# A change to a kernel

A Trainium2 kernel in raw Bass. Each change is traced through the code before it is run; then its result is given, and at the end why.

## The inputs

From the reference program:

~~~python
D_MODEL = 1024
BATCH = 1
SEQ = 256
DEPTH = 2
EPS = 1e-6
GLA_HEADS = 4
GLA_DK = 128
GLA_DV = 256
GLA_GATE_RANK = 16
GLA_GATE_TAU = 16.0
GLA_CHUNK = 64
GLA_PROJ = GLA_HEADS * (2 * GLA_DK + 2 * GLA_DV) + GLA_GATE_RANK
SWA_HEADS = 16
SWA_KV_HEADS = 4
SWA_GROUP = SWA_HEADS // SWA_KV_HEADS
SWA_HEAD_DIM = 64
SWA_WINDOW = 128
SWA_BLOCK = 128
ROT_DIM = SWA_HEAD_DIM // 4
ROPE_THETA = 500000.0
PEER_HEADS = 8
PEER_N_KEYS = 128
PEER_EXPERTS = PEER_N_KEYS * PEER_N_KEYS
PEER_TOPK = 16
PEER_QDIM = 256
PEER_BLOCK = 128
DEPTH_2 = 1
RET_HEADS = 4
RET_DK = 256
RET_DV = 256
RET_CHUNK = 128
MLA_HEADS = 8
MLA_NOPE = 128
MLA_ROPE = 64
MLA_V = 128
MLA_Q_LORA = 384
MLA_KV_LORA = 256
ATTN_BLOCK = 128
ROPE_THETA_2 = 10000.0
N_GROUPS = 4
EXPERTS_PER_GROUP = 8
TOP_K = 2
D_EXPERT = 256
RET_QK_W = RET_HEADS * RET_DK
RET_V_W = RET_HEADS * RET_DV
MLA_V_W = MLA_HEADS * MLA_V
IN_W = sum(SPLITS)
_drawn_inputs = setup_inputs
def setup_inputs(seed=0):
    out = dict(first_inputs(seed))
    for name, value in second_inputs(seed + 1).items():
        if name != "x":
            out[name + "_2"] = value
    return out
def setup_inputs(seed=0):
    import zlib
    import numpy as np
    out = dict(_drawn_inputs(seed))
    spreads = {}
    factors = {'norm_g': 3.077,
     'gla_b_g2': 3.75,
     'gla_norm_g': 5.56,
     'kv_mod_b': 4.792,
     'kv_norm_g': 8.0,
     'swa_sinks': 6.986,
     'norm1_2': 7.397,
     'norm2_2': 4.484,
     'q_norm_2': 8.0,
     'kv_norm_2': 8.0,
     'b_grp_2': 8.0,
     'b_exp_2': 6.089,
     'final_norm_2': 2.844}
    for name, (base, spread) in spreads.items():
        noise = np.random.default_rng([zlib.crc32(name.encode()), seed]).standard_normal(out[name].shape)
        drawn = base * np.exp(spread * noise) if base else spread * noise
        out[name] = __import__('jax').numpy.asarray(drawn.astype(out[name].dtype))
    for name, factor in factors.items():
        out[name] = (out[name] * factor).astype(out[name].dtype)
    return out
~~~

## The kernel

This version passes the check below. Parts that the changes do not touch are left out, as marked.

~~~python
from contextlib import ExitStack
import numpy as np
import concourse.bass as bass
from concourse import mybir
F32 = mybir.dt.float32
F32R = mybir.dt.float32r
I32 = mybir.dt.int32
U32 = mybir.dt.uint32
ALU = mybir.AluOpType
ACT = mybir.ActivationFunctionType
AX = mybir.AxisListType
P = 128
D = 1024
T = 256
DC = D // P
TT = T // P
# ... lines 17 to 20 left out
SH, SKV, SHD = 16, 4, 64
PH, NK, TOPK = 8, 128, 16
# ... lines 23 to 26 left out
NE = NG * EG
HG = 4
NEG = -1.0e30
# ... lines 30 to 40 stand in the diff
V_FIRST = 16
N_V = NK
V_ROWS = 3 * NK // 2
# ... lines 44 to 49 left out
MODS_DOWN = ((56, 88), (104, 136))
MODS_UP = (((40, 56), (88, 104)), ((136, 152),))
UP_ROWS = 16
UP_FROM = tuple(NK - 2 * UP_ROWS * len(segs) for segs in MODS_UP)
UP_DONE = tuple(UP_ROWS * sum(len(segs) for segs in MODS_UP[:l]) for l in range(3))
MODS_MOE = (152, 160)
BLOCKS = TT * 2
STEPS = NE + BLOCKS - 1
# ... lines 58 to 60 left out
SPLIT = [(name, k) for name, first, last in
# ... lines 62 to 75 left out
N_SLOTS = sum(n for _, n in STREAM)
# ... lines 77 to 85 left out
def offsets(table):
    at, out = 0, {}
# ... lines 88 to 109 left out
def shape_constants():
# ... lines 111 to 115 left out
    c["iota"] = np.tile(r, (P, 1))
# ... lines 117 to 154 left out
        for jb, lo in ((0, 0), (1, P)):
# ... lines 156 to 158 left out
    c["slots"] = np.tile(np.arange(BLOCKS * P), (P, 1))
# ... lines 160 to 163 left out
def block_program(nc, stream, vecs, xin, pos, wg2, subk, consts, consts_g, consts_s, consts2, consts_e, out):
    ctx = ExitStack()
    with ctx:
        def sb(name, shape, dt=F32):
            return ctx.enter_context(nc.sbuf_tensor(name, shape, dt))
        ring_all = sb("ring", [P, RING, CH])
        ring = [ring_all[:, i, :] for i in range(RING)]
        xT = sb("xT", [P, DC, T])
        hT = sb("hT", [P, DC, T])
        modv = sb("modv", [P, 160])
# ... lines 174 to 180 left out
        rs = sb("rs", [P, T])
        mean = sb("mean", [P, 4, T])
        route = mean[:, 0:3, :]
# ... lines 184 to 192 stand in the diff
        ARENA = NK * T
        N_LOADS = 5
        ROUTE_TILE = 56
        arena_at = nc.sbuf_base
        arena = sb("arena", [P, ARENA])
        def rounded(name, at, n):
            return nc.alloc_sbuf_tensor_at(name, [P, n], F32R, offset=arena_at + 4 * at)[:, :]
        bank = [ctx.enter_context(nc.psum_tensor(f"bank{i}", [P, 512], F32)) for i in range(8)]
        root = bank[6][:, T:2 * T]
        def V(name):
            return vec[:, VO[name][0]:VO[name][1]]
        def C(name):
            return cst[:, CO[name][0]:CO[name][1]]
        ident, ones, iota = C("ident"), C("ones"), C("iota")
        one_col = C("cols")[:, 4:5]
# ... lines 208 to 219 left out
        def sem(name):
            if name not in sems:
                sems[name] = ctx.enter_context(nc.semaphore(name))
            return sems[name]
        counts = {}
        def signal(name):
            counts[name] = counts.get(name, 0) + 1
            return sem(name)
        def signalled(name):
            return counts[name]
# ... lines 230 to 239 left out
        def head_rows(h, heads):
            per = heads // DC
# ... lines 242 to 245 left out
        ring_free = sem("ring_free")
        up_landed = [sem(f"up_landed{i}") for i in range(2)]
# ... lines 248 to 265 left out
        G, R, A, S, M, E, B, G2 = (Bag() for _ in range(8))
# ... lines 267 to 305 left out
        W = arena[:, 0:NK * T].rearrange("p (i t) -> p i t", i=NK)
# ... lines 307 to 315 left out
        S.k = ph(4 * T).rearrange("p (c t) -> p c t", c=4)
        S.v = ph(TT * 512).rearrange("p (a n) -> p a n", a=2)
        S.q = ph(8 * T).rearrange("p (c t) -> p c t", c=8)
        S.tmp = ph(T)
        S.cst = ph(NCS)
        S.h = ph(8 * T).rearrange("p (c t) -> p c t", c=8)
        S.mask, S.perm = S.cst[:, 0:384], S.cst[:, 384:384 + P]
# ... lines 323 to 365 left out
        E.upto, E.before = rope_c[:, 0:NE], rope_c[:, NE:2 * NE]
# ... lines 367 to 371 left out
        E.row = rope_s[:, 180:180 + STEPS]
        E.steps = rs[:, 0:5 * 36].bitcast(I32).rearrange("p (r s) -> p r s", r=5)
        UP_ROW, DOWN_ROW, BLOCK_NO, SLOT_AT, GATE_AT = range(5)
        E.slots = mean[:, 1:4, :].rearrange("p a t -> p (a t)")[:, CEO["slots"][0]:CEO["slots"][1]]
# ... lines 376 to 378 left out
        E.first = rounded("e_first", 18 * CH, CH).rearrange("p (a s) -> p a s", a=2)
        E.sort = rounded("e_sort", 19 * CH, CH).rearrange("p (a s) -> p a s", a=2)
        E.back = a_parts[:, :, :, :].rearrange("p x a t -> p (x a) t")
# ... lines 382 to 409 left out
        def v_used(sp, n, c, it=0):
# ... lines 411 to 426 left out
        def mod_parts(seg):
            if seg == MODS_GLA:
                return [arena[:, 2 * CH + i * P:2 * CH + (i + 1) * P] for i in range(24)]
            if seg == MODS_MOE:
                return [arena[:, ARENA - 3 * CH + i * P:ARENA - 3 * CH + (i + 1) * P] for i in range(8)]
            return [hT[:, 4 + i, 0:P] for i in range(4)]
        def first_buffer(i):
            return arena[:, 5 * CH + (i % 2) * CH:5 * CH + (i % 2 + 1) * CH]
        def first_part(i):
            return arena[:, 7 * CH + i * P:7 * CH + (i + 1) * P]
# ... lines 437 to 443 stand in the diff
            def slots(it, lo, hi):
                for k in range(lo, hi):
                    s = (at + k) % RING
                    sp.wait_ge(ring_free, it * RING + (at + k + 1))
                    sp.dma_start(ring[s][:, :], stream[it * RING + (main_row(at) + k)]).then_inc(landed[s], 16)
# ... lines 449 to 468 stand in the diff
                if RING <= i < RING + FIRST_MODS:
                    m = i - RING
                    if m in DIRECT_MODS:
                        sp.wait_ge(sem("first_direct"), DIRECT_MODS.index(m) + 1)
                    else:
                        sp.wait_ge(sem("first_product"), SUMMED_MODS.index(m) + 1)
# ... lines 475 to 477 left out
            def loads(first, last):
                whole = (last - first) // RING
                row = main_row(first)
                with sp.Fori(0, whole) as r:
                    for s in range(RING):
                        slot_ = (first + s) % RING
# ... lines 484 to 487 left out
            def mod_load(seg, m):
                j = mod_number(m)
                if m >= seg[0] + 2:
                    sp.wait_ge(sem("mod_made"), j - 1)
                sp.dma_start(mod_buffers(seg)[j % 2], stream[mod_row(m)]).then_inc(mod_landed[j % 2], 16)
            def loads_with_mods(first, last, seg, m, at):
                for i in range(first, last):
                    load(i)
                    for _ in range(at.count(i)):
                        mod_load(seg, m)
                        m += 1
                return m
# ... lines 500 to 514 stand in the diff
                for c in range(V_FIRST, V_FIRST + DRING):
                    if c % DRING < DRING - RING:
                        sp.wait_ge(sem(f"{n}_gated"), RING * (c % DRING + 1))
                    else:
                        v_used(sp, n, c - DRING)
                    v_load(c)
# ... lines 521 to 537 left out
            at = [8, 10, 14, gla + 1] + [gla + 2 + 3 * i // 2 for i in range(14)] + [gla + 27] * 6
# ... lines 539 to 570 left out
            row = step_row(UP_ROW, 1)
            for u in (2, 3):
                up_load(u, bass.ds(row, 4))
            row = step_row(UP_ROW, 2)
# ... lines 575 to 579 left out
            for p in range(3, STEPS):
                row = step_row(UP_ROW, p)
# ... lines 582 to 584 left out
                row = step_row(DOWN_ROW, p - 1)
# ... lines 586 to 589 left out
            row = step_row(DOWN_ROW, STEPS - 1)
# ... lines 591 to 817 left out
        def peer_pe(pe, l):
# ... lines 819 to 822 left out
            for a in range(TT):
                for h in range(PH):
# ... lines 825 to 829 left out
                    for half in range(2):
                        mm = pe.matmul(t[:, half * NK:(half + 1) * NK], R.q[:, 2 * h + half, a * P:(a + 1) * P],
                                       R.subk[:, half, :], start=True, stop=True)
# ... lines 833 to 835 left out
            up_pe(pe, l, 0, ROUTE_TILE)
            pe.wait_ge(sem(f"{n}_picked"), TT)
            for a in range(TT):
# ... lines 839 to 881 stand in the diff
                        w = w_parts[half % HALVES]
                        for q in range(4):
                            ws = slice(q * P, (q + 1) * P)
                            for i, (wp, hp) in enumerate(((0, 0), (0, 1), (1, 0))):
                                mm = pe.matmul(bank[k][:, 0:T], w[:, wp, ws], h_parts[:, hp, 4 * j + q, :],
                                               start=(j == 0 and q == 0 and i == 0),
                                               stop=(j == 1 and q == 3 and i == 2))
                                if j == 0 and q == 0 and i == 0:
                                    mm.then_inc(ring_free, 1)
                        mm.then_inc(sem(f"{n}_half_free"), 1)
                    if rows is not None and k % 2:
                        i = k // 2
                        pe.wait_ge(sem("up_made"), it * 2 + (UP_DONE[l] + UP_ROWS * rows + i + 1))
                        column(pe, bank[7][:, bass.ds(it * 2 + (UP_ROWS * rows + i), 1)], up_part(i)).then_inc(sem("up_column"), 1)
# ... lines 896 to 901 stand in the diff
                          start=False, stop=False, skip_group_check=True)
            with pe.Fori(0, NK // 16) as it:
                for k in range(16):
                    for e in range(2):
                        half = 2 * k + e
                        pe.wait_ge(sem(f"{n}_low"), it * 32 + (2 * NK + half + 1))
# ... lines 908 to 940 left out
        def attention_pe(pe, n, heads, vcols, vtok):
            def turned(h):
# ... lines 943 to 961 left out
        def swa_pe(pe):
# ... lines 963 to 981 left out
            def scores(h, t):
                c, rows = h // 2, slice((h % 2) * SHD, (h % 2 + 1) * SHD)
# ... lines 984 to 1345 left out
        def peer_act(act, l):
            n = f"p{l}"
            evict_split(act, evictions(act, f"peer{l}_q", f"{n}_q", lambda j: R.q[:, j, :], 16))
            base = MO[f"peer{l}_u"][0]
            def high(i_k, count, landing, table):
                slot_ = (table + i_k) % RING
                act.wait_ge(landed[slot_], landing)
                for j in range(2):
                    half = 2 * i_k + j
# ... lines 1355 to 1363 stand in the diff
                for h in range(PH):
                    copy_act(act, R.s[:, a, 2 * h:2 * h + 2, :], f"{n}_s{a}{h}",
                             lambda t: t[:, 0:2 * NK].rearrange("p (g n) -> p g n", g=2))
# ... lines 1367 to 1400 stand in the diff
                for j in range(2):
                    half = 2 * k + j
                    act.wait_ge(sem(f"{n}_parts_free"), it * 32 + (half + 1))
# ... lines 1404 to 1410 stand in the diff
                               ACT.Copy).then_inc(sem(f"{n}_ahigh"), 1)
            for k in range(16):
                down_high(k)
            with act.Fori(0, NK // 16 - 1) as it:
# ... lines 1415 to 1435 left out
        def attention_copies_act(act, n, heads, split):
            def out(h):
                act.wait_ge(full_sem(f"{n}_o{h}"), filled(f"{n}_o{h}"))
                rows, c = head_rows(h, heads)
# ... lines 1440 to 1463 left out
        def mix_act(act):
# ... lines 1465 to 1486 left out
            at = work.index(next(of for of in work if of[0] == ("gate_r", 0)))
            first, second = work[at][1], work[at + 1][1]
# ... lines 1489 to 1533 left out
            def high(u):
                act.wait_ge(sem(f"v_landed{u % RAWS}"), V_LANDED[0] + 16 * (u // RAWS + 1))
                if u >= PARTED:
                    act.wait_ge(sem("e_half"), u - PARTED + 1)
                for s in (slice(0, 2), slice(2, 4)):
                    act.activation(E.hl[u % PARTED][:, 0, s, :], E.raw[:, u % RAWS, s, :], ACT.Copy).then_inc(sem("e_high"), 1)
# ... lines 1540 to 1635 left out
            dve.tensor_tensor(t, r, r, ALU.mult).then_inc(signal("dve_step"), 1)
            dve.wait_ge(sem("dve_step"), signalled("dve_step"))
            dve.scalar_tensor_tensor(t, t, -0.5, m, ALU.mult, ALU.mult).then_inc(signal("dve_step"), 1)
            dve.wait_ge(sem("dve_step"), signalled("dve_step"))
            dve.scalar_tensor_tensor(r if out is None else out, t, 1.5, r, ALU.add, ALU.mult).then_inc(signal("dve_step"), 1)
            dve.wait_ge(sem("dve_step"), signalled("dve_step"))
# ... lines 1642 to 1654 left out
            dve.tensor_scalar(w, mean[:, 0, :], EPS, None, ALU.mult).then_inc(signal("dve_step"), 1)
            dve.wait_ge(sem("dve_step"), signalled("dve_step"))
# ... lines 1657 to 1664 left out
            dve.wait_ge(sem("dve_step"), signalled("dve_step"))
# ... lines 1666 to 1670 left out
                dve.tensor_copy(h_parts[:, 0, cs, :], src[:, cs, :]).then_inc(signal("dve_step"), 1)
                dve.wait_ge(sem("dve_step"), signalled("dve_step"))
# ... lines 1673 to 1677 left out
            dve.tensor_copy(h_parts[:, 0, 0:4, :], A.o[:, 0:4, :]).then_inc(signal("dve_step"), 1)
            dve.wait_ge(sem("dve_step"), signalled("dve_step"))
# ... lines 1680 to 1705 left out
                dve.tensor_scalar(tmp, r, lim, step, op, ALU.mult).then_inc(signal("dve_step"), 1)
                dve.wait_ge(sem("dve_step"), signalled("dve_step"))
                dve.tensor_tensor(r, r, tmp, ALU.add).then_inc(signal("dve_step"), 1)
                dve.wait_ge(sem("dve_step"), signalled("dve_step"))
            dve.tensor_scalar(r, r, PI_IN, -PI_IN, ALU.min, ALU.max).then_inc(signal("dve_step"), 1)
            dve.wait_ge(sem("dve_step"), signalled("dve_step"))
# ... lines 1712 to 1726 left out
                    dve.tensor_tensor(buf[:, 0:w], buf[:, 0:w], buf[:, w:2 * w], ALU.add).then_inc(signal("dve_step"), 1)
                    dve.wait_ge(sem("dve_step"), signalled("dve_step"))
# ... lines 1729 to 1732 left out
            dve.tensor_tensor(modv[:, 0:FIRST_MODS], t[:, 0:FIRST_MODS], V("mod_b")[:, 0:FIRST_MODS], ALU.add).then_inc(free_sem("mod"), 1)
# ... lines 1734 to 1738 left out
            dve.tensor_tensor(modv[:, at], tile_of(f"mods{g}")[:, 0:8], V("mod_b")[:, at], ALU.add).then_inc(free_sem(f"mods{g}"), 1)
# ... lines 1740 to 1744 left out
            dve.tensor_copy(ang, posi).then_inc(signal("dve_step"), 1)
            dve.wait_ge(sem("dve_step"), signalled("dve_step"))
            dve.tensor_scalar(ang, ang, inv, None, ALU.mult).then_inc(signal("dve_step"), 1)
            dve.wait_ge(sem("dve_step"), signalled("dve_step"))
            dve.tensor_scalar(k.bitcast(I32), ang, 1.0 / TWO_PI, None, ALU.mult).then_inc(signal("dve_step"), 1)
            dve.wait_ge(sem("dve_step"), signalled("dve_step"))
            dve.tensor_copy(kf, k.bitcast(I32)).then_inc(signal("dve_step"), 1)
            dve.wait_ge(sem("dve_step"), signalled("dve_step"))
            for c in (C1, C2, C3):
                dve.scalar_tensor_tensor(ang, kf, -c, ang, ALU.mult, ALU.add).then_inc(signal("dve_step"), 1)
                dve.wait_ge(sem("dve_step"), signalled("dve_step"))
            wrap(dve, ang, kf)
            dve.tensor_scalar(rope_s[:, :], ang, 1.0, None, ALU.mult).then_inc(signal("dve_step"), 1)
            dve.wait_ge(sem("dve_step"), signalled("dve_step"))
            dve.tensor_scalar(rope_c[:, :], ang, TWO_PI / 4, None, ALU.add).then_inc(signal("dve_step"), 1)
            dve.wait_ge(sem("dve_step"), signalled("dve_step"))
# ... lines 1761 to 1763 left out
            dve.tensor_scalar(rope_s[:, :], rope_s[:, :], sign, None, ALU.mult).then_inc(signal("dve_step"), 1)
            dve.wait_ge(sem("dve_step"), signalled("dve_step"))
        def gains_dve(dve, which):
            for i, g, at in which:
                dve.scalar_tensor_tensor(gain[:, i, :], modv[:, at:at + 8], 1.0, V(g), ALU.add, ALU.mult).then_inc(signal("dve_step"), 1)
            dve.wait_ge(sem("dve_step"), signalled("dve_step"))
        def exp_dve(dve, dst, x, tmp, tmp2):
            k = tmp.bitcast(I32)
            dve.tensor_scalar(k, x, 1.0 / LN2, None, ALU.mult).then_inc(signal("dve_step"), 1)
            dve.wait_ge(sem("dve_step"), signalled("dve_step"))
            dve.tensor_copy(tmp2, k).then_inc(signal("dve_step"), 1)
            dve.wait_ge(sem("dve_step"), signalled("dve_step"))
            dve.scalar_tensor_tensor(x, tmp2, -LN2_HI, x, ALU.mult, ALU.add).then_inc(signal("dve_step"), 1)
# ... lines 1777 to 1793 left out
        def gla_dve(dve):
# ... lines 1795 to 1838 left out
            for n in range(NCH - 1):
                for h in range(GH):
# ... lines 1841 to 1845 left out
                    else:
                        ins = dve.scalar_tensor_tensor(new, G.st[:, h, n % 2, :], G.dec[:, h, n:n + 1], t[:, 0:GDV],
# ... lines 1848 to 1852 left out
            for h in range(GH):
                dve.wait_ge(sem("g_sq"), h + 1)
                ins = dve.tensor_tensor(G.o[:, 2 * h:2 * h + 2, :], bank[4 + h][:, :].rearrange("p (e t) -> p e t", e=2),
# ... lines 1856 to 1874 left out
                    dve.tensor_tensor(G.o[:, 2 * h:2 * h + 2, :], G.o[:, 2 * h:2 * h + 2, :],
                                      r[:, h % 2:h % 2 + 1, :].broadcast_to([P, 2, T]), ALU.mult).then_inc(signal("g_y"), 1)
            for g in (3, 4):
# ... lines 1878 to 1910 stand in the diff
            values_p = bank[7][:, TOPK:TOPK + 256].rearrange("p (g k) -> p g k", g=16)
            parts_dve(dve, n, f"{l}b")
            for j in range(2, 16):
                split_lows(dve, f"peer{l}_q", j)
            dve.tensor_copy(iota16, iota[:, 0:TOPK]).then_inc(signal("dve_step"), 1)
            dve.wait_ge(sem("dve_step"), signalled("dve_step"))
            for a in range(TT):
# ... lines 1918 to 2008 left out
                dve.tensor_tensor(w3, w3,
                                            R.sum[:, 8:16].unsqueeze(2).broadcast_to([P, PH, TOPK]), ALU.mult).then_inc(signal(f"{n}_picked"), 1)
                dve.wait_ge(sem(f"{n}_picked"), signalled(f"{n}_picked"))
            for a in range(TT):
                dve.wait_ge(sem("turned"), TT * l + a + 1)
# ... lines 2014 to 2057 stand in the diff
                    dve.wait_ge(sem(f"{n}_high"), it * 32 + (2 * NK + half + 1))
                    w = d_parts[half % DHALVES]
                    dve.tensor_tensor(w[:, 1, :], v_slot(l, k)[:, j * 512:(j + 1) * 512],
                                      w[:, 0, :].bitcast(F32), ALU.subtract).then_inc(sem(f"{n}_low"), 1)
                dve.wait_ge(sem(f"{n}_ahigh"), it * 16 + (k + 1))
                dve.tensor_tensor(a_parts[:, k % 2, 1, :], W[:, bass.ds(it * 16 + k, 1), :].rearrange("p i t -> p (i t)"),
                                  a_parts[:, k % 2, 0, :].bitcast(F32), ALU.subtract).then_inc(sem(f"{n}_gated"), 1)
# ... lines 2065 to 2072 left out
            lo, hi = MODS_DOWN[l]
# ... lines 2074 to 2261 left out
        def moe_dve(dve):
# ... lines 2263 to 2301 left out
            def step(ins):
                ins.then_inc(signal("dve_step"), 1)
                dve.wait_ge(sem("dve_step"), signalled("dve_step"))
# ... lines 2305 to 2372 left out
            def low(u):
                for i, s in enumerate((slice(0, 2), slice(2, 4))):
                    dve.wait_ge(sem("e_high"), 2 * u + i + 1)
                    ins = dve.tensor_tensor(E.hl[u % PARTED][:, 1, s, :], E.raw[:, u % RAWS, s, :],
                                            E.hl[u % PARTED][:, 0, s, :].bitcast(F32), ALU.subtract)
                ins.then_inc(sem("e_low"), 1)
            def hidden(p):
                at = dve.value_load(E.steps[0:1, GATE_AT, p:p + 1], min_val=0, max_val=BLOCKS * NE - 1)
# ... lines 2381 to 2406 left out
            def y_low(c):
                cs = slice(c * P, (c + 1) * P)
                dve.wait_ge(sem("e_yhigh"), c + 1)
                dve.tensor_tensor(E.yp[1][:, :, cs], E.y[:, :, cs], E.yp[0][:, :, cs].bitcast(F32), ALU.subtract).then_inc(sem("e_ylow"), 1)
# ... lines 2411 to 2413 left out
            for c in range(DC):
                if c + 3 < DC:
                    y_low(c + 3)
# ... lines 2417 to 2442 stand in the diff
            c2_b = cact[:, 8:16].unsqueeze(2).broadcast_to([P, DC, P])
            for lo, hi, c in ((0, 2, c_b), (2, 8, c2_b if l else c_b)):
                with pool.Fori(0, hi - lo) as it:
                    for i in range(4):
                        j = j0 + 4 * lo + i
                        mod_pool(pool, seg, i, j, c, it)
        def moe_pool(pool):
            for a in range(TT):
                for h in range(2):
                    tile, ds = f"e_xt{a}{h}", slice(h * 512, (h + 1) * 512)
# ... lines 2453 to 2455 left out
            for u in range(2):
                for i, s in enumerate((slice(0, 2), slice(2, 4))):
                    pool.wait_ge(sem("e_high"), 2 * u + i + 1)
                    ins = pool.tensor_tensor(E.hl[u][:, 1, s, :], E.raw[:, u, s, :], E.hl[u][:, 0, s, :].bitcast(F32), ALU.subtract)
# ... lines 2460 to 2465 left out
            for p in range(1, STEPS):
                at = pool.value_load(E.steps[0:1, SLOT_AT, p:p + 1], min_val=0, max_val=(BLOCKS - 1) * P)
# ... lines 2468 to 2475 left out
        def mod_pool(pool, seg, i, j, c_b, it=None):
            buf, part = mod_buffers(seg)[j % 2], mod_parts(seg)[i % len(mod_parts(seg))]
            b3 = buf.rearrange("p (k n) -> p k n", k=DC)
            step = lambda k: 3 * j + k if it is None else it * 12 + (3 * j + k)
# ... lines 2480 to 2623 left out
~~~

## The check

Each version is built for the chip and then run in the instruction-level simulator with its race detector on. The run must end, and the outputs must be finite and agree with the reference within bounds. A version can fail by a data race, a semaphore race, a deadlock, NaN or inf, wrong values, a read of memory that it has not written, or a refusal by the build. The simulator fills memory that was never written with NaN and refuses most reads of bytes that still belong to an earlier tile.

## Change 1, to the kernel above

~~~diff
--- before.py
+++ after.py
@@ -30,11 +30,9 @@
 LOW = -3.0e38
 RING = 4
 HALVES = 4
-TURN = 16
-GROUPS = TURN // 4
-SCALED_G = (0, 2)
-PICKED_G = (1, 3)
-RELU_G = 3
+GROUP = 4
+GROUPS = T // GROUP
+TABLE_TILE = NK - GROUPS
 CH = 1024
 DHALVES = 8
 DRING = 8
@@ -184,9 +182,9 @@
         h_parts = sb("h_parts", [P, 2, DC, T], F32R)
         w_all = sb("w_parts", [P, HALVES, 2, CH // 2], F32R)
         w_parts = [w_all[:, i, :, :] for i in range(HALVES)]
-        hot1 = hT[:, :, :].rearrange("p s (k n) -> p (s k) n", k=2)
-        hot2 = h_parts[:, 0, :, :].rearrange("p s (k n) -> p (s k) n", k=2)
         a_parts = sb("a_parts", [P, 2, 2, T], F32R)
+        hot1 = hT[:, 4:8, :].rearrange("p s (k n) -> p (s k) n", k=2)
+        hot2 = a_parts[:, :, :, :].rearrange("p x a t -> p (x a t)").rearrange("p (s n) -> p s n", n=P)
         spare = h_parts[:, :, :, :].rearrange("p a c t -> p (a c t)")
         d_parts = [w_parts[i][:, :, :] for i in range(HALVES)]
         d_parts += [spare[:, i * CH:(i + 1) * CH].rearrange("p (a n) -> p a n", a=2) for i in range(DHALVES - HALVES)]
@@ -437,7 +435,7 @@
         def mod_number(m):
             return m - FIRST_MODS - sum(hi - lo for segs in MODS_UP for lo, hi in segs if m >= hi)
         def up_buffer(i):
-            return hT[:, 4 * i:4 * i + 4, :].rearrange("p c t -> p (c t)")
+            return hT[:, 2 * i:2 * i + 2, :].rearrange("p c t -> p (c t)")
         def up_part(i):
             return rs[:, i * P:(i + 1) * P]
         def up_loads(sp, l):
@@ -449,20 +447,21 @@
             for n, (lo, hi) in enumerate(MODS_UP[l]):
                 at = MO[f"peer{l}_u"][0] + UP_FROM[l] + 2 * UP_ROWS * n
                 row, done = mod_row(lo), UP_DONE[l] + UP_ROWS * n
-                for i in range(2):
-                    if n == 0:
-                        sp.wait_ge(ring_free, at - RING)
-                    if done:
-                        sp.wait_ge(sem("up_made"), done - 1 + i)
-                    sp.dma_start(up_buffer(i), stream[row + 3 * i]).then_inc(up_landed[i], 16)
                 if n == 0:
                     slots(-1, 0, RING)
+                for k in range(4):
+                    r, i = k // 2, k % 2
+                    slots(0, k, k + 1)
+                    if done + r:
+                        sp.wait_ge(sem("up_made" if i else "up_half"), done + r)
+                    sp.dma_start(up_buffer(i), stream[row + 3 * r, :, i * 512:(i + 1) * 512]).then_inc(up_landed[i], 16)
                 with sp.Fori(0, UP_ROWS // 2 - 1) as it:
-                    for i in range(2):
-                        slots(it, 2 * i, 2 * i + 2)
-                        sp.wait_ge(sem("up_made"), it * 2 + (done + i + 1))
-                        sp.dma_start(up_buffer(i), stream[it * 6 + (row + 3 * (i + 2))]).then_inc(up_landed[i], 16)
-                slots(UP_ROWS // 2 - 1, 0, RING)
+                    for k in range(4):
+                        r, i = k // 2, k % 2
+                        slots(it, RING + k, RING + k + 1)
+                        sp.wait_ge(sem("up_made" if i else "up_half"), it * 2 + (done + 2 + r))
+                        sp.dma_start(up_buffer(i), stream[it * 6 + (row + 3 * (2 + r)), :, i * 512:(i + 1) * 512])\
+                          .then_inc(up_landed[i], 16)
         @block.sync
         def _(sp):
             def load(i, row=None):
@@ -500,15 +499,15 @@
             def v_loads(l):
                 n, base, seg = f"p{l}", SO[f"peer{l}_v"][0], MODS_DOWN[l]
                 j0, row0 = mod_number(seg[0]), mod_row(seg[0])
-                def v_load(c):
+                def v_load(c, row=True):
                     sp.dma_start(v_slot(l, c), stream[base + 3 * (c // 2) + c % 2]).then_inc(v_landed(c), 16)
-                    if c % 4 == 3:
+                    if row and c % 4 == 3:
                         mod_load(seg, seg[0] + c // 4)
                 for c in range(RING):
                     sp.wait_ge(sem(f"{n}_low"), 2 * (NK - RING + c + 1))
-                    if c == RING - 1:
-                        sp.wait_ge(sem(f"{n}_table_free"), GROUPS + T // 4)
-                    v_load(c)
+                    v_load(c, False)
+                sp.wait_ge(sem(f"{n}_applied"), GROUPS + 2)
+                mod_load(seg, seg[0])
                 for c in range(RING, V_FIRST):
                     v_used(sp, n, c - RING)
                     v_load(c)
@@ -839,43 +838,35 @@
                 for k in range(3):
                     mm = pe.transpose(bank[4 + a][:, k * P:(k + 1) * P], R.pick[:, a, k, :], ident)
                 mm.then_inc(sem("turned"), 1)
-            if UP_FROM[l] > ROUTE_TILE:
-                up_pe(pe, l, ROUTE_TILE, UP_FROM[l])
+            up_pe(pe, l, ROUTE_TILE, TABLE_TILE)
             if l == 0:
                 pe.sem_inc(sem("up_column"), 2)
-            for i in range(len(MODS_UP[l])):
-                first = UP_FROM[l] + 2 * UP_ROWS * i
-                up_pe(pe, l, first, first + 2 * UP_ROWS, rows=i)
-            pe.sem_inc(sem(f"{n}_hot_free"), GROUPS)
-            pe.sem_inc(sem(f"{n}_table_free"), GROUPS)
-            pe.sem_inc(sem(f"{n}_parts_free"), HALVES)
-            with pe.Fori(0, T // TURN) as it:
-                for k in range(GROUPS):
-                    pe.wait_ge(sem(f"{n}_table_free"), it * GROUPS + (k + 1))
-                    if k == RELU_G:
-                        pe.wait_ge(sem(f"{n}_relu_hot2"), it + 1)
-                    else:
-                        pe.wait_ge(sem(f"{n}_hot2"), it * (GROUPS - 1) + (k + 1))
-                    if k in PICKED_G:
-                        pe.wait_ge(sem(f"{n}_picked_hot"), it * len(PICKED_G) + (PICKED_G.index(k) + 1))
-                    else:
-                        pe.wait_ge(sem(f"{n}_scaled_hot"), it * len(SCALED_G) + (SCALED_G.index(k) + 1))
-                    for s in range(4 * k, 4 * k + 4):
-                        mm = pe.matmul(bank[4 + k][:, (s % 4) * P:(s % 4 + 1) * P], hot2[:, s, :].bitcast(F32),
-                                       hot1[:, s, :], start=True, stop=True)
-                    mm.then_inc(sem(f"{n}_hot_free"), 1)
-            pe.wait_ge(sem(f"{n}_table_free"), GROUPS + T // 4)
-            pe.wait_ge(sem(f"{n}_hot_free"), GROUPS + T // 4)
-            pe.sem_inc(sem(f"{n}_parts_free"), DHALVES - HALVES)
-            pe.wait_ge(sem(f"{n}_gelu"), NK)
+            pe.sem_inc(sem(f"{n}_tabled"), 2)
+            for half in range(2):
+                first = TABLE_TILE + NK // 4 * half
+                up_pe(pe, l, first, first + NK // 4, rows=(first - UP_FROM[l]) // (2 * UP_ROWS) if first >= UP_FROM[l] else None,
+                      tables=GROUPS // 2 * half)
+            pe.sem_inc(sem(f"{n}_parts_free"), DHALVES)
+            pe.wait_ge(sem(f"{n}_applied"), GROUPS + 2)
             down_pe(pe, l)
             pe.wait_ge(sem("mods"), l + 1)
             act_y, dve_y = sem(f"{n}_ysb"), sem(f"{n}_ysb_dve")
             back_pe(pe, n, "kv" if l == 0 else "mid", {0: ((act_y, 1), (dve_y, 1)), 2: ((act_y, 2), (dve_y, 2))})
-        def up_pe(pe, l, first, last, rows=None):
+        def table_pe(pe, n, it, k, first):
+            pe.wait_ge(sem(f"{n}_hots"), it * 4 + (first + k + 1))
+            pe.wait_ge(sem(f"{n}_applied"), it * 4 + (first + k + 1))
+            for s in range(GROUP):
+                slot_ = GROUP * (k % 2) + s
+                mm = pe.matmul(bank[4 + k % 2][:, s * P:(s + 1) * P], hot2[:, slot_, :].bitcast(F32), hot1[:, slot_, :],
+                               start=True, stop=True)
+            mm.then_inc(sem(f"{n}_tabled"), 1)
+        def up_pe(pe, l, first, last, rows=None, tables=None):
             n = f"p{l}"
             with pe.Fori(0, (last - first) // 4) as it:
                 for k in range(4):
+                    if tables is not None:
+                        table_pe(pe, n, it, k, tables)
+                        pe.wait_ge(sem(f"{n}_gated_tile"), it * 4 + (tables + k + 1))
                     for j in range(2):
                         half = 2 * k + j
                         pe.wait_ge(sem(f"{n}_low"), it * 8 + (2 * first + half + 1))
@@ -896,6 +887,8 @@
         def down_pe(pe, l):
             n = f"p{l}"
             for b in range(4, 8):
+                if b == 7:
+                    pe.wait_ge(sem("up_rows"), l + 1)
                 pe.matmul(bank[b][:, 0:384], C("cols")[0:1, 5:6].broadcast_to([1, P]), cst[0:1, 0:384],
                           start=True, stop=False, skip_group_check=True)
                 pe.matmul(bank[b][:, 384:512], C("cols")[0:1, 5:6].broadcast_to([1, P]), cst[0:1, 0:P],
@@ -1355,9 +1348,9 @@
                     act.wait_ge(sem(f"{n}_half_free"), count + (j + 1))
                     act.activation(w_parts[half % HALVES][:, 0, :], ring[slot_][:, j * 512:(j + 1) * 512],
                                    ACT.Copy).then_inc(sem(f"{n}_high"), 1)
-            def gelu(i, k, count):
+            def gelu(i, k, count, out=None):
                 act.wait_ge(sem(f"{n}_half_free"), HALVES + count)
-                act.activation(W[:, i, :], bank[k][:, 0:T], ACT.Gelu).then_inc(sem(f"{n}_gelu"), 1)
+                act.activation(W[:, i, :] if out is None else out, bank[k][:, 0:T], ACT.Gelu).then_inc(sem(f"{n}_gelu"), 1)
             def tile_at(i):
                 return 16 * ((base + i) // RING + 1)
             for a in range(TT):
@@ -1367,34 +1360,26 @@
                     if a == TT - 1 and h in (2, 5):
                         high(h // 3, 2 * (h // 3), tile_at(h // 3), base)
             high(2, 4, tile_at(2), base)
-            for first, last in ((0, ROUTE_TILE), (ROUTE_TILE, NK - 8)):
-                if first:
-                    act.wait_ge(sem(f"{n}_picked"), TT)
-                with act.Fori(first // 8, last // 8) as it:
-                    for k in range(8):
-                        gelu(bass.ds(it * 8 + k, 1), k % 4, it * 16 + 2 * (k + 1))
-                        high((k + 3) % 8, it * 16 + 2 * (k + 3), it * 32 + tile_at(k + 3), base)
+            with act.Fori(0, ROUTE_TILE // 8) as it:
+                for k in range(8):
+                    gelu(bass.ds(it * 8 + k, 1), k % 4, it * 16 + 2 * (k + 1))
+                    high((k + 3) % 8, it * 16 + 2 * (k + 3), it * 32 + tile_at(k + 3), base)
+            act.wait_ge(sem(f"{n}_picked"), TT)
+            for i in range(ROUTE_TILE, TABLE_TILE):
+                gelu(slice(i, i + 1), i % 4, 2 * (i + 1))
+                if i == ROUTE_TILE:
+                    act.wait_ge(sem("turned"), TT * (l + 1))
+                at = TABLE_TILE + 4 * (i - ROUTE_TILE)
+                act.activation(W[:, at:at + 4, :], W[:, 0:4, :], ACT.Copy, scale=0.0, bias=1.0).then_inc(sem(f"{n}_ones"), 1)
+                high((i + 3) % 8, 2 * (i + 3), tile_at(i + 3), base)
+            with act.Fori(TABLE_TILE // 8, NK // 8 - 1) as it:
+                for k in range(8):
+                    gelu(None, k % 4, it * 16 + 2 * (k + 1), bank[k % 4][:, 0:T])
+                    high((k + 3) % 8, it * 16 + 2 * (k + 3), it * 32 + tile_at(k + 3), base)
             for i in range(NK - 8, NK):
-                gelu(slice(i, i + 1), i % 4, 2 * (i + 1))
+                gelu(None, i % 4, 2 * (i + 1), bank[i % 4][:, 0:T])
                 if i + 3 < NK:
                     high((i + 3) % 8, 2 * (i + 3), tile_at(i + 3), base)
-            act.wait_ge(sem("negated"), l + 1)
-            for it in range(T // TURN):
-                for i, k in enumerate(SCALED_G):
-                    act.wait_ge(sem(f"{n}_diff"), it * GROUPS + (k + 1))
-                    part = hot1[:, 4 * k:4 * k + 4, :]
-                    act.activation(part, part, ACT.Abs).then_inc(sem(f"{n}_abs"), 1)
-                    act.wait_ge(sem(f"{n}_abs"), it * len(SCALED_G) + (i + 1))
-                    for s in range(4 * k, 4 * k + 4):
-                        tok = slice(it * TURN + s, it * TURN + s + 1)
-                        ins = act.activation(hot1[:, s, :], hot1[:, s, :], ACT.Relu, scale=mean[:, 3, tok],
-                                             bias=route[:, 2, tok])
-                    ins.then_inc(sem(f"{n}_scaled_hot"), 1)
-                act.wait_ge(sem(f"{n}_diff2"), it + 1)
-                part = hot2[:, 4 * RELU_G:4 * RELU_G + 4, :]
-                act.activation(part, part.bitcast(F32), ACT.Abs).then_inc(sem(f"{n}_abs2"), 1)
-                act.wait_ge(sem(f"{n}_abs2"), it + 1)
-                act.activation(part, part.bitcast(F32), ACT.Relu, scale=-1.0, bias=one_col).then_inc(sem(f"{n}_relu_hot2"), 1)
             def down_high(k, it=0):
                 c = k
                 act.wait_ge(v_landed(c), it * 32 + v_landed_at(l, c))
@@ -1404,7 +1389,9 @@
                     act.activation(d_parts[half % DHALVES][:, 0, :], v_slot(l, c)[:, j * 512:(j + 1) * 512],
                                    ACT.Copy).then_inc(sem(f"{n}_high"), 1)
                 if k == 0:
-                    act.wait_ge(sem(f"{n}_table_free"), GROUPS + T // 4)
+                    act.wait_ge(sem(f"{n}_applied"), GROUPS + 2)
+                if k == 1:
+                    act.wait_ge(sem(f"{n}_gated_tile"), GROUPS + 4)
                 if k >= 2:
                     act.wait_ge(sem(f"{n}_parts_free"), it * 32 + (DHALVES + 2 * (k - 1)))
                 act.activation(a_parts[:, k % 2, 0, :], W[:, bass.ds(it * 16 + k, 1), :].rearrange("p i t -> p (i t)"),
@@ -1878,33 +1865,32 @@
                 mods_dve(dve, g)
             gains_dve(dve, ((1, "ng0b", 32),))
             update_dve(dve, "g_out", mod(16))
-        def up_mods_dve(dve, l):
-            sums = [bank[6][:, i * P:(i + 1) * P] for i in range(2)]
+        def up_row_dve(dve, l, row, done, j, it=0):
             c = cact[:, 8 * l:8 * l + 8]
-            steps = 2 * (DC - 1)
-            for n in range(len(MODS_UP[l])):
-                done = UP_DONE[l] + UP_ROWS * n
-                with dve.Fori(0, UP_ROWS // 2) as it:
-                    for k in range(DC):
-                        for i in range(2):
-                            w = up_buffer(i)[:, k * P:(k + 1) * P]
-                            if k == 0:
-                                dve.wait_ge(up_landed[i], it * 16 + (done * 8 + 16))
-                                dve.tensor_scalar(sums[i], w, c[:, 0:1], None, ALU.mult).then_inc(sem("up_step"), 1)
-                                continue
-                            dve.wait_ge(sem("up_step"), it * steps + (done // 2 * steps + 2 * k - 1 + i))
-                            if k < DC - 1:
-                                dve.scalar_tensor_tensor(sums[i], w, c[:, k:k + 1], sums[i], ALU.mult, ALU.add)\
-                                   .then_inc(sem("up_step"), 1)
-                            else:
-                                dve.wait_ge(sem("up_column"), it * 2 + (done + i + 1))
-                                dve.scalar_tensor_tensor(up_part(i), w, c[:, k:k + 1], sums[i], ALU.mult, ALU.add)\
-                                   .then_inc(sem("up_made"), 1)
+            r = row % 2
+            total = bank[6][:, r * P:(r + 1) * P]
+            at = lambda n, per: it * (2 * per) + ((done + row) * per + n)
+            w = up_buffer(j // 4)[:, j % 4 * P:(j % 4 + 1) * P]
+            if j % 4 == 0:
+                dve.wait_ge(up_landed[j // 4], at(16, 16))
+            if j == 0:
+                dve.tensor_scalar(total, w, c[:, 0:1], None, ALU.mult).then_inc(sem("up_step"), 1)
+                return
+            if j == 4:
+                dve.wait_ge(sem("up_half"), at(1, 1))
+            else:
+                dve.wait_ge(sem("up_step"), at(j if j < 4 else j - 1, 6))
+            if j == 7:
+                dve.wait_ge(sem("up_column"), at(1, 1))
+            out = up_part(r) if j == 7 else total
+            dve.scalar_tensor_tensor(out, w, c[:, j:j + 1], total, ALU.mult, ALU.add)\
+               .then_inc(sem({3: "up_half", 7: "up_made"}.get(j, "up_step")), 1)
+        def up_rows_dve(dve, l):
             dve.wait_ge(sem("up_column"), UP_DONE[l + 1] + 2)
             for n, (lo, hi) in enumerate(MODS_UP[l]):
-                dve.tensor_tensor(modv[:, lo:hi], bank[7][:, UP_ROWS * n:UP_ROWS * (n + 1)], V("mod_b")[:, lo:hi], ALU.add)\
-                   .then_inc(signal("dve_step"), 1)
-            dve.wait_ge(sem("dve_step"), signalled("dve_step"))
+                ins = dve.tensor_tensor(modv[:, lo:hi], bank[7][:, UP_ROWS * n:UP_ROWS * (n + 1)], V("mod_b")[:, lo:hi], ALU.add)
+            ins.then_inc(sem("up_rows"), 1)
+            dve.wait_ge(sem("up_rows"), l + 1)
         def peer_dve(dve, l):
             n = f"p{l}"
             iota16 = bank[7][:, 0:TOPK]
@@ -2014,44 +2000,60 @@
                 dve.tensor_copy(route[:, :, a * P:(a + 1) * P],
                                 bank[4 + a][:, 0:384].rearrange("p (k t) -> p k t", k=3)).then_inc(sem(f"{n}_route"), 1)
             dve.wait_ge(sem(f"{n}_route"), TT)
-            dve.tensor_scalar(mean[:, 3, :], route[:, 2, :], -1.0, None, ALU.mult).then_inc(sem("negated"), 1)
-            up_mods_dve(dve, l)
-            dve.wait_ge(sem(f"{n}_gelu"), NK)
-            def apply_tables(it, k):
-                dve.wait_ge(sem(f"{n}_hot_free"), it * GROUPS + (GROUPS + k + 1))
-                part = W[:, :, bass.ds(it * TURN + 4 * k, 4)]
-                dve.tensor_tensor(part, part, bank[4 + k][:, :].rearrange("p (t i) -> p i t", t=4),
-                                  ALU.mult).then_inc(sem(f"{n}_table_free"), 1)
-            iota_p, gates_p = bank[0][:, 0:P], bank[0][:, P:P + T]
-            dve.tensor_copy(iota_p, iota)
-            dve.tensor_copy(gates_p, route[:, 2, :]).then_inc(signal("dve_step"), 1)
-            dve.wait_ge(sem("dve_step"), signalled("dve_step"))
-            def ones2(it, k):
-                dve.wait_ge(sem(f"{n}_hot_free"), it * GROUPS + (k + 1))
-                dve.tensor_tensor(hot2[:, 4 * k:4 * k + 4, :], iota_p.unsqueeze(1).broadcast_to([P, 4, P]),
-                                  route[:, 1, bass.ds(it * TURN + 4 * k, 4)].unsqueeze(2).broadcast_to([P, 4, P]),
-                                  ALU.is_equal).then_inc(sem(f"{n}_hot2"), 1)
-            def picked(it, k):
-                dve.wait_ge(sem(f"{n}_diff"), it * GROUPS + (k + 1))
-                part = hot1[:, 4 * k:4 * k + 4, :]
-                dve.scalar_tensor_tensor(part, part, 0.0, gates_p[:, bass.ds(it * TURN + 4 * k, 4)].unsqueeze(2)
-                                         .broadcast_to([P, 4, P]), ALU.is_equal, ALU.mult).then_inc(sem(f"{n}_picked_hot"), 1)
-            for k in range(GROUPS):
-                if k != RELU_G:
-                    ones2(0, k)
-            picked(0, 1)
-            with dve.Fori(0, T // TURN - 1) as it:
-                for k in range(GROUPS):
-                    apply_tables(it, k)
-                    if k != RELU_G:
-                        ones2(it + 1, k)
-                    if k == 0:
-                        picked(it, 3)
-                picked(it + 1, 1)
-            for k in range(GROUPS):
-                apply_tables(T // TURN - 1, k)
-                if k == 0:
-                    picked(T // TURN - 1, 3)
+            iota_p = bank[6][:, T:T + P]
+            dve.tensor_copy(iota_p, iota).then_inc(signal("dve_step"), 1)
+            dve.memset(W[:, TABLE_TILE + NK // 4:NK, :], 1.0).then_inc(signal("dve_step"), 1)
+            dve.wait_ge(sem("dve_step"), signalled("dve_step"))
+            dve.sem_inc(sem(f"{n}_applied"), 2)
+            dve.sem_inc(sem(f"{n}_gated_tile"), 4)
+            def row_step(first, it, k, j):
+                if first >= UP_FROM[l] - TABLE_TILE:
+                    i = (first + TABLE_TILE - UP_FROM[l]) // (2 * UP_ROWS)
+                    up_row_dve(dve, l, k // 2, UP_DONE[l] + UP_ROWS * i, 4 * (k % 2) + j, it)
+            def make_hots(first, it, k, tokens):
+                at = it * 16 + GROUP * (first + k)
+                if tokens[0] == 0:
+                    dve.wait_ge(sem(f"{n}_tabled"), it * 4 + (first + k + 1))
+                for s in tokens:
+                    dve.tensor_scalar(hot1[:, GROUP * (k % 2) + s, :], iota_p, route[:, 0, bass.ds(at + s, 1)],
+                                      route[:, 2, bass.ds(at + s, 1)], ALU.is_equal, ALU.mult)
+                    row_step(first, it, k, s)
+            def finish_hots(first, it, k):
+                at = it * 16 + GROUP * (first + k)
+                dve.tensor_tensor(hot2[:, GROUP * (k % 2):GROUP * (k % 2 + 1), :], iota_p.unsqueeze(1).broadcast_to([P, GROUP, P]),
+                                  route[:, 1, bass.ds(at, GROUP)].unsqueeze(2).broadcast_to([P, GROUP, P]), ALU.is_equal)                   .then_inc(sem(f"{n}_hots"), 1)
+            def apply_table(first, it, k):
+                dve.wait_ge(sem(f"{n}_tabled"), it * 4 + (first + k + 3))
+                dve.wait_ge(sem(f"{n}_gated_tile"), it * 4 + (first + k + 3))
+                part = W[:, :, bass.ds(it * 16 + GROUP * (first + k), GROUP)]
+                dve.tensor_tensor(part, part, bank[4 + k % 2][:, :].rearrange("p (t i) -> p i t", t=GROUP), ALU.mult)\
+                   .then_inc(sem(f"{n}_applied"), 1)
+            def gate_tile(first, it, k, last=0):
+                dve.wait_ge(sem(f"{n}_applied"), it * 4 + (first + k + 4 - last))
+                dve.wait_ge(sem(f"{n}_gelu"), it * 4 + (TABLE_TILE + first + k + 1))
+                part = W[:, bass.ds(it * 4 + (TABLE_TILE + first + k), 1), :].rearrange("p i t -> p (i t)")
+                dve.tensor_tensor(part, part, bank[k % 4][:, 0:T], ALU.mult).then_inc(sem(f"{n}_gated_tile"), 1)
+            def step(first, it, k, skip=False):
+                make_hots(first, it, k, (0, 1))
+                if skip and k == 1:
+                    dve.wait_ge(sem(f"{n}_ones"), TABLE_TILE - ROUTE_TILE)
+                if not skip or k >= 1:
+                    apply_table(first, it, k - 1)
+                make_hots(first, it, k, (2, 3))
+                finish_hots(first, it, k)
+                if not skip or k >= 2:
+                    gate_tile(first, it, k - 2)
+            for k in range(4):
+                step(0, 0, k, True)
+            for first, turns in ((4, GROUPS // 8 - 1), (GROUPS // 2, GROUPS // 8)):
+                back = 1 if first == 4 else 0
+                with dve.Fori(back, turns + back) as it:
+                    for k in range(4):
+                        step(first - 4 * back, it, k)
+            apply_table(GROUPS, 0, -1)
+            gate_tile(GROUPS, 0, -2)
+            gate_tile(GROUPS, 0, -1, 1)
+            up_rows_dve(dve, l)
             def down_low(k, it=0):
                 for j in range(2):
                     half = 2 * k + j
@@ -2417,26 +2419,17 @@
                 update_dve(dve, "e_y", mod(112 + 40), (c,))
         def peer_pool(pool, l):
             n, base = f"p{l}", MO[f"peer{l}_u"][0]
+            def lows(it, k):
+                for j in range(2):
+                    half = 2 * k + j
+                    pool.wait_ge(sem(f"{n}_high"), it * 8 + (half + 1))
+                    w = w_parts[half % HALVES]
+                    pool.tensor_tensor(w[:, 1, :], ring[(base + k) % RING][:, j * 512:(j + 1) * 512],
+                                       w[:, 0, :].bitcast(F32), ALU.subtract).then_inc(sem(f"{n}_low"), 1)
             with pool.Fori(0, NK // 4) as it:
                 for k in range(4):
-                    for j in range(2):
-                        half = 2 * k + j
-                        pool.wait_ge(sem(f"{n}_high"), it * 8 + (half + 1))
-                        w = w_parts[half % HALVES]
-                        pool.tensor_tensor(w[:, 1, :], ring[(base + k) % RING][:, j * 512:(j + 1) * 512],
-                                           w[:, 0, :].bitcast(F32), ALU.subtract).then_inc(sem(f"{n}_low"), 1)
-            pool.wait_ge(sem(f"{n}_route"), TT)
-            with pool.Fori(0, T // TURN) as it:
-                for k in range(GROUPS):
-                    pool.wait_ge(sem(f"{n}_hot_free"), it * GROUPS + (k + 1))
-                    pool.tensor_tensor(hot1[:, 4 * k:4 * k + 4, :], iota.unsqueeze(1).broadcast_to([P, 4, P]),
-                                       route[:, 0, bass.ds(it * TURN + 4 * k, 4)].unsqueeze(2).broadcast_to([P, 4, P]),
-                                       ALU.subtract).then_inc(sem(f"{n}_diff"), 1)
-                pool.wait_ge(sem(f"{n}_gelu"), NK)
-                pool.tensor_tensor(hot2[:, 4 * RELU_G:4 * RELU_G + 4, :], iota.unsqueeze(1).broadcast_to([P, 4, P]),
-                                   route[:, 1, bass.ds(it * TURN + 4 * RELU_G, 4)].unsqueeze(2).broadcast_to([P, 4, P]),
-                                   ALU.subtract).then_inc(sem(f"{n}_diff2"), 1)
-            pool.wait_ge(sem(f"{n}_hot_free"), GROUPS + T // 4)
+                    lows(it, k)
+            pool.wait_ge(sem(f"{n}_applied"), GROUPS + 2)
             seg = MODS_DOWN[l]
             first, j0 = (0, 2)[l], mod_number(seg[0])
             c_b = cact[:, 0:8].unsqueeze(2).broadcast_to([P, DC, P])
~~~

### Trace

1. Hunks in order.
 - Constants: GROUP=4, GROUPS=64, TABLE_TILE=64.
 - Overlays: hot1 becomes hT[:,4:8], hot2 becomes a_parts; each holds 8 slots of 128.
 - Up loads: half-row buffers of 512 floats in hT[:,0:4], a new semaphore up_half, reordered slots.
 - v_loads: the first mod row waits for applied.
 - peer PE: table_pe writes banks 4/5 inside up_pe; semaphores tabled, hots, applied, gated_tile; DHALVES in one sem_inc; up_rows before bank 7.
 - ACT: gelu in place in banks 0-3, ones in W tiles 64-95, one-hot work removed.
 - DVE: rows in eight pieces, hots, apply, gate; iota_p in bank 6.
 - Pool: only lows, then a wait for applied.

2. Group counts. `dve.sem_inc(sem(f"{n}_applied"), 2)` and `pe.sem_inc(sem(f"{n}_tabled"), 2)` seed both at 2. Group g on PE needs hots g+1 and applied g+1: g=0 and 1 pass on the seed, g=2 needs applied 3, which is group 0, the last user of bank 4. make_hots g needs tabled g+1, so group g-2 has been read from its slots. apply g waits tabled g+3, exactly its own matmuls. The loops give g=0..3, then it=1..7 with first 0 (4..31), then it=0..7 with first 32 (32..63). The final apply has 64-1=63, bank 4+(-1)%2=5, matching 63%2=1.

3. Tile gating. gated_tile is seeded at 4; PE tile g needs g+1, so tile g-4 was gated before its bank is reused. In step g, apply(g-1) asks gated_tile g+2; after gate(g-3) it is 4+(g-2)=g+2. gate(g-2) asks applied g+2; after apply(g-1) it is 2+g. At the end gate 62 asks 66, gate 63 with last=1 asks 63+4-1=66, and the count ends at 68=GROUPS+4, which ACT awaits at k==1. For g<4 the banks hold tiles 60-63, whose gelu comes on ACT before the `high` that PE's wait on `low` for tile 64+g rests on.

4. Are W tiles complete before the first multiplication? Tiles 0-63 get gelu. Tiles 64-95 get ones, at = 64,68,...,92. Tiles 96-127 come from `dve.memset(W[:, TABLE_TILE + NK // 4:NK, :], 1.0)`. Step 1 waits ones 8 before apply 0; the eighth ones follows gelu(63) on ACT, a strict FIFO queue. The memset is covered by the dve_step wait. Ones read W[:,0:4] with scale 0; those tiles are finite, and gelu 0-3 completed long before, through PE's half_free. Routing data there is finished: ACT waits picked and turned, DVE waits route. Table times gelu commutes, so the values stand.

5. Row pieces. Per row up_step gets 6 increments (j=0,1,2,4,5,6), up_half one, up_made one. j=1,2,3 wait 1,2,3; j=4 waits up_half; j=5,6,7 wait 4,5,6. Row m waits up_landed 16m+16. Layer 0: first=0 gives i=0, first=32 gives i=1 with done=16. Layer 1: UP_FROM=96, no rows at first=0, then i=0 with done=32. PE's column at odd k uses up_part(k//2), the same half of rs. up_column is seeded 2, so row m waits for column m-2 before rewriting that part.

6. Up loads. Row m's first half waits up_half m, its second up_made m; rows 0, 1, then it*2+2+r match. Slots formerly ran it=-1..7; now -1, 0, then RING+k for it=0..6, the same set. The removed `ring_free, at - RING` wait is subsumed by slots(-1), which asks more.

7. Could the new order lock SP, ACT, PE and DVE? At the start, up loads k=0,1 have no up wait in layer 0. High for tile 66 precedes gelu 64 on ACT and needs slots(0,2), preceded only by those two loads. Load k=2 needs up_half 1, made in step 0, which needs tabled 1 (seed) and load 0. DVE step 1 needs ones 8, issued before high(66). Midway, load g needs a row piece of step g-2 and step g needs table g-1; neither needs high(g+3). PE's up_made wait at odd tile g concerns a row finished in step g. The initial offset of ring_free is left out. The slot for tile g cannot need more than tile g-1 started, and load g is used in step g, so no cycle closes.

8. Bank conflicts. PE table g and DVE apply g-1 use opposite banks 4/5. gelu then gate on banks 0-3 are ordered by gelu and gated_tile. Bank 6 carries sums and iota_p, DVE only, until applied 66. Bank 7 is protected by `pe.wait_ge(sem("up_rows"), l + 1)`. Banks 2/3 may still be gated when down_pe begins, but it opens only banks 4-7. The target bank of the mod products is left out.

9. `pe.sem_inc(sem(f"{n}_parts_free"), DHALVES)` runs on the sequencer and proves no completion, as the Trainium skill's PSUM page warns for a trailing increment. Does ACT overwrite w_parts or h_parts early? Its gelu of tile 127 waited half_free for the last matmul, which closes both. a_parts is held by applied at k==0, since hot2 was read before tabled 66.

10. hT. Pool parts at hT[4+i] and the first mod load wait applied 66, after all tables. Buffer hT[:,0:4] was last read by row pieces issued before apply 63 on the same FIFO. The definition of mod_buffers is left out, but its former wait was likewise all tables applied.

11. Operand rules. apply and gate take one PSUM and one SBUF tensor; row updates read only `total` from PSUM; finish_hots reads iota_p from PSUM and route from SBUF; all PSUM writes are fp32. The make_hots scalars are [P,1] fp32, both of one dtype, but at loop-register offsets. The old ACT code used static token slices for such scalars. The Trainium skill does not say whether a pointer scalar may be addressed by register, and no printed line refuses it; some build risk remains. ACT.Copy with immediate scale and bias fits out = func(scale*in+bias).

12. No fault is met on the printed lines. The riskiest new access is DVE apply on W beside ACT's ones and in-place gelu; `dve.wait_ge(sem(f"{n}_ones"), TABLE_TILE - ROUTE_TILE)` and the gelu wait in gate_tile close it. Residual risks are the register-addressed scalars and the left-out mod buffers and banks. The forecast is a pass.

Verdict before the run: it passes the check (chance of passing: 73 in 100).

### Result

The version passed the check.

## Why change 1 passed

A near version failed with a data race:

~~~text
RaceCondition: Single-core race (core 0)
READ(arena) without proper synchronization with prior op WRITE(arena) which is DVE instruction #572, but this READ is only synchronized with DVE instructions through #568.
Prior Instruction I-17353 : DVE TensorTensor wait:S[p0_tabled]>=4 out=[dt.float32@arena_set+4:[[32768, 128], [256, 128], [1, 4]]] in=[dt.float32@arena_set+4:[[32768, 128], [256, 128], [1, 4]], dt.float32@bank5_set:[[512, 128], [1, 128], [128, 4]]] op=AluOpType.mult  update:S[p0_applied]++1
[cut]
~~~

From that version to this one (the hunks that bear on the fault; one other is left out):

~~~diff
--- before.py
+++ after.py
@@ -2011,40 +2011,47 @@
                     i = (first + TABLE_TILE - UP_FROM[l]) // (2 * UP_ROWS)
                     up_row_dve(dve, l, k // 2, UP_DONE[l] + UP_ROWS * i, 4 * (k % 2) + j, it)
-            def make_hots(first, it, k):
-                dve.wait_ge(sem(f"{n}_tabled"), it * 4 + (first + k + 1))
+            def make_hots(first, it, k, tokens):
                 at = it * 16 + GROUP * (first + k)
-                for s in range(GROUP):
-                    ins = dve.tensor_scalar(hot1[:, GROUP * (k % 2) + s, :], iota_p, route[:, 0, bass.ds(at + s, 1)],
-                                            route[:, 2, bass.ds(at + s, 1)], ALU.is_equal, ALU.mult)
+                if tokens[0] == 0:
+                    dve.wait_ge(sem(f"{n}_tabled"), it * 4 + (first + k + 1))
+                for s in tokens:
+                    dve.tensor_scalar(hot1[:, GROUP * (k % 2) + s, :], iota_p, route[:, 0, bass.ds(at + s, 1)],
+                                      route[:, 2, bass.ds(at + s, 1)], ALU.is_equal, ALU.mult)
                     row_step(first, it, k, s)
+            def finish_hots(first, it, k):
+                at = it * 16 + GROUP * (first + k)
                 dve.tensor_tensor(hot2[:, GROUP * (k % 2):GROUP * (k % 2 + 1), :], iota_p.unsqueeze(1).broadcast_to([P, GROUP, P]),
                                   route[:, 1, bass.ds(at, GROUP)].unsqueeze(2).broadcast_to([P, GROUP, P]), ALU.is_equal)                   .then_inc(sem(f"{n}_hots"), 1)
             def apply_table(first, it, k):
                 dve.wait_ge(sem(f"{n}_tabled"), it * 4 + (first + k + 3))
+                dve.wait_ge(sem(f"{n}_gated_tile"), it * 4 + (first + k + 3))
                 part = W[:, :, bass.ds(it * 16 + GROUP * (first + k), GROUP)]
                 dve.tensor_tensor(part, part, bank[4 + k % 2][:, :].rearrange("p (t i) -> p i t", t=GROUP), ALU.mult)\
                    .then_inc(sem(f"{n}_applied"), 1)
-            def gate_tile(first, it, k):
+            def gate_tile(first, it, k, last=0):
+                dve.wait_ge(sem(f"{n}_applied"), it * 4 + (first + k + 4 - last))
                 dve.wait_ge(sem(f"{n}_gelu"), it * 4 + (TABLE_TILE + first + k + 1))
                 part = W[:, bass.ds(it * 4 + (TABLE_TILE + first + k), 1), :].rearrange("p i t -> p (i t)")
                 dve.tensor_tensor(part, part, bank[k % 4][:, 0:T], ALU.mult).then_inc(sem(f"{n}_gated_tile"), 1)
+            def step(first, it, k, skip=False):
+                make_hots(first, it, k, (0, 1))
+                if skip and k == 1:
+                    dve.wait_ge(sem(f"{n}_ones"), TABLE_TILE - ROUTE_TILE)
+                if not skip or k >= 1:
+                    apply_table(first, it, k - 1)
+                make_hots(first, it, k, (2, 3))
+                finish_hots(first, it, k)
+                if not skip or k >= 2:
+                    gate_tile(first, it, k - 2)
             for k in range(4):
-                make_hots(0, 0, k)
-                if k == 1:
-                    dve.wait_ge(sem(f"{n}_ones"), TABLE_TILE - ROUTE_TILE)
-                if k >= 1:
-                    apply_table(0, 0, k - 1)
-                if k >= 2:
-                    gate_tile(0, 0, k - 2)
+                step(0, 0, k, True)
             for first, turns in ((4, GROUPS // 8 - 1), (GROUPS // 2, GROUPS // 8)):
                 back = 1 if first == 4 else 0
                 with dve.Fori(back, turns + back) as it:
                     for k in range(4):
-                        make_hots(first - 4 * back, it, k)
-                        apply_table(first - 4 * back, it, k - 1)
-                        gate_tile(first - 4 * back, it, k - 2)
+                        step(first - 4 * back, it, k)
             apply_table(GROUPS, 0, -1)
             gate_tile(GROUPS, 0, -2)
-            gate_tile(GROUPS, 0, -1)
+            gate_tile(GROUPS, 0, -1, 1)
             up_rows_dve(dve, l)
             def down_low(k, it=0):
~~~

The tightest place is W on the Vector queue. `apply_table` g rewrites tokens 4g to 4g+3 of all 128 tiles. `gate_tile` then reads and rewrites a whole tile of 256 tokens, so each pair overlaps.

In the near version the third step ran `apply_table(0, 0, 1)` and directly after it `gate_tile(0, 0, 0)`, which waited only on `gelu`. The message names the write: `wait:S[p0_tabled]>=4`, arena offset +4, bank5, which is group 1 writing tokens 4 to 7. Its reader is cut; it is likely this gate of tile 64.

Here the gate first waits `applied` for 0+0+4 = 4, which is the seed of 2 plus applies 0 and 1. In the other direction, `apply_table` g waits `gated_tile` g+3, the seed of 4 plus gates 0 to g-2. At the end both gates ask 66, and the seed plus 64 applies is 66.

The deciding rule comes from the message and from the skill's VectorE page: queue order on one engine does not make a read after a write safe; for the check a wait that covers the write, or an explicit drain, must come between. Splitting `make_hots` puts other instructions between the two, but the waits give the proof.

On a chip. No chip run of this version is shown, and a pass in the simulator leaves that open.

The trace in hindsight. Step 3 decided it: its counts g+2 for both waits, and 66 for both final gates, recount correctly. It used them to show that the waits can be met and banks reused, and never said that they order overlapping same-engine accesses to W. Step 12 accordingly named the ACT accesses as the riskiest, not the Vector pair. Step 10 leans on "the same FIFO" together with the wait for applied 66. Steps 7, 8 and 10 rest partly on left-out lines. The pass settles step 11's doubt: the build takes `[P,1]` scalars at loop-register offsets. It also settles, for the simulator, the left-out mod buffers and banks.

To carry over. When a change interleaves two Vector updates that cut one SBUF array along different axes, check that before each comes a wait that covers the other's last overlapping write, or an explicit drain, and that the final, unrolled calls ask a count that is reached.
